# A change to a kernel

A Trainium2 kernel in raw Bass. Each change is traced through the code before it is run; then its result is given, and at the end why.

## The inputs

From the reference program:

~~~python
D_MODEL = 1024
BATCH = 1
SEQ = 512
DEPTH = 1
HEAD_DIM = 64
ATTN_SCALE = HEAD_DIM ** -0.5
SWA_Q_HEADS = 8
SWA_KV_HEADS = 2
SWA_GROUP = SWA_Q_HEADS // SWA_KV_HEADS
SWA_WINDOW = 128
SWA_BLOCK = 128
MOBA_HEADS = 8
MOBA_BLOCK = 256
MOBA_TOPK = 3
MOBA_Q_CHUNK = 32
NUM_BUCKETS = 32
MAX_EXACT = NUM_BUCKETS // 2
MAX_DISTANCE = 2048
N_ATTN_HEADS = SWA_Q_HEADS + MOBA_HEADS
SWA_Q_W = SWA_Q_HEADS * HEAD_DIM
SWA_KV_W = SWA_KV_HEADS * HEAD_DIM
MOBA_W = MOBA_HEADS * HEAD_DIM
N_BRANCHES = 2
IN_WIDTHS = (SWA_Q_W, SWA_KV_W, SWA_KV_W, MOBA_W, MOBA_W, MOBA_W, D_MODEL, D_MODEL)
IN_TOTAL = SWA_Q_W + 2 * SWA_KV_W + 3 * MOBA_W + N_BRANCHES * D_MODEL
D_FF = 4 * D_MODEL
N_MOD = 6
RMS_EPS = 1e-6
DEPTH_2 = 2
CHUNK = 64
N_A = DEPTH_2 // 2
N_B = DEPTH_2 - N_A
CONV_WIDTH = 3
N_HEADS = 16
HEAD_DIM_2 = D_MODEL // N_HEADS
D_FF_2 = -(-8 * D_MODEL // (3 * 256)) * 256
Q_BLOCK = 128
LN_EPS = 1e-5
DEEPNORM_ALPHA = (2.0 * DEPTH_2) ** 0.25
def setup_inputs(seed=0):
    out = dict(first_inputs(seed))
    for name, value in second_inputs(seed + 1).items():
        if name != "x":
            out[name + "_2"] = value
    return out
def setup_inputs(seed=0):
    import zlib
    import numpy as np
    out = dict(_drawn_inputs(seed))
    spreads = {}
    factors = {'norm1_g': 8.0,
     'norm2_g': 3.367,
     'attn_sinks': 64.0,
     'final_g': 2.922,
     'b_ada_2': 4.093,
     'w_ada_kv_2': 2.913,
     'b_ada_kv_2': 8.0,
     'w_k_2': 5.517,
     'w_f_2': 8.0,
     'b_f_2': 8.0,
     'attn_w_q_2': 5.52}
    for name, (base, spread) in spreads.items():
        noise = np.random.default_rng([zlib.crc32(name.encode()), seed]).standard_normal(out[name].shape)
        drawn = base * np.exp(spread * noise) if base else spread * noise
        out[name] = __import__('jax').numpy.asarray(drawn.astype(out[name].dtype))
    for name, factor in factors.items():
        out[name] = (out[name] * factor).astype(out[name].dtype)
    return out
~~~

## The kernel

This version passes the check below. Parts that the changes do not touch are left out, as marked.

~~~python
import math
from contextlib import ExitStack
import numpy as np
import concourse.bass as bass
from concourse import mybir
F = mybir.dt.float32
R = mybir.dt.float32r
ALU = mybir.AluOpType
ACT = mybir.ActivationFunctionType
P = 128
T = 512
D = 1024
# ... lines 13 to 53 left out
class Signal:
    def __init__(self, sem):
        self.sem, self.n, self.at = sem, 0, {}
# ... lines 57 to 59 left out
    def also(self, *event, by=1):
        assert self.at.setdefault(event, self.n) == self.n, event
        return by
class Waits:
    def __init__(self, eng, counting):
        self.eng, self.counting, self.met = eng, counting, {}
    def wait_ge(self, signal, *event):
        if self.counting:
            return
        value = signal.at[event]
        if value > self.met.get(signal.sem.name, 0):
            self.met[signal.sem.name] = value
            self.eng.wait_ge(signal.sem, value)
# ... lines 73 to 82 left out
def plan_b(w, c0):
    SLOTS.append(("B", w, 0, c0))
def plan_ffn2(l):
    for f in range(5):
        if f == 4:
            plan_b(f"gate{l}", 2560)
            plan_b(f"up{l}", 2560)
            SLOTS.append(("C", f"down{l}", 2560, 0))
# ... lines 91 to 121 left out
AT_FOX = len(SLOTS)
for _g in range(4):
    plan_b("w_k_2", 256 * _g)
    plan_b("w_v_2", 256 * _g)
AT_O = len(SLOTS)
for _g in range(4):
    plan_b("attn_w_o_2", 256 * _g)
AT_LAST = len(SLOTS)
plan_ffn2(1)
PIECED = set(range(4, 12)) | set(range(AT_FOX + 3, AT_O + 2)) | {
    s + 1 for s in (AT_MLP, AT_CONV, AT_FFN, AT_Q, AT_LAST)}
SEQ = {"causal": ["v0", "t2", "v1", "t3", "+t0", "v2", "+t1", "v3"],
       "swa": ["v0", "v1", "+t0", "v2", "v3", "+t1"]}
LEAD = {"causal": [8, 8, 8, 9, 10, 11, 12, 12], "swa": [10, 11, 12, 12, 12, 13]}
NORM = {"causal": 1, "swa": 0}
OFF = {"causal": [0, 128, 384, 768], "swa": [0, 128, 384, 640]}
TGROUPS = {"causal": [[0], [1], [2], [3]], "swa": [[0, 1], [2, 3]]}
TBASE = {"causal": [0, 512, 896, 1152], "swa": [0, 256, 512, 768]}
TNEED = {"causal": [0, 1, 2, 3], "swa": [0, 0, 1, 1]}
TBLOCKS = {"causal": {j: list(range(j, 4)) for j in range(4)}, "swa": {0: [0, 1], 1: [1, 2], 2: [2, 3], 3: [3]}}
def job_units(job):
    kind, slot = job
    if kind == "o":
        yield ("idle",)
        yield ("take", slot)
        for i in range(2):
            for kt in range(5):
                yield ("unit", job, i, kt)
        return
    yield ("take", slot)
    for i in range(2):
        for u in range(8):
            yield ("unit", job, i, u)
        yield ("evac", job, i)
def attention_steps(kinds, jobs, quota, first):
    steps, pieces = [], []
    n_heads = len(kinds)
    def one_unit():
        for job in jobs:
            for step in job_units(job):
                if step[0] == "take":
                    while pieces:
                        steps.append(pieces.pop(0))
                    steps.append(step)
                    if step[1] + 1 in PIECED and step[1] + 1 >= first:
                        pieces.extend(("piece", step[1] + 1, c) for c in range(4))
                elif step[0] == "evac":
                    steps.append(step)
                else:
                    steps.append(step)
                    yield
    units = one_unit()
    def fill(n):
        for _ in range(n):
            next(units, None)
            if pieces:
                steps.append(pieces.pop(0))
    started, tiled = [0], [0]
    def start(n):
        while started[0] < min(n, n_heads):
            steps.append(("start", started[0]))
            started[0] += 1
    def tiles(n):
        while tiled[0] < min(n, 4 * n_heads):
            steps.append(("score", tiled[0] // 4, tiled[0] % 4))
            tiled[0] += 1
            start(tiled[0] // 4 + 2)
    start(2)
    for n in range(8):
        tiles(n + 1)
        fill(1)
    steps.append(("norm", 0))
    fill(1)
    for g in (0, 1):
        steps.append(("t", 0, g))
        fill(1)
    for n, kind in enumerate(kinds):
        nxt = n + 1 < n_heads
        seq = SEQ[kind]
        extra = max(0, quota[n] - len(seq))
# ... lines 202 to 207 stand in the diff
                steps.append((step[1], n + 1, int(step[2])))
# ... lines 209 to 214 stand in the diff
    return steps
JOBS1 = [("qb0", 3), ("qb1", 4), ("k1", 5), ("v1", 6), ("k0", 7), ("v0", 8), ("g0", 9), ("g1", 10)]
STEPS1 = attention_steps(["swa"] * 8 + ["causal"] * 8, JOBS1, [8] * 16, 4)
JOBS2 = [(f"f{w}{g}", AT_FOX + 2 * g + (w == "v")) for g in (1, 2, 3) for w in "kv"] + [("o", AT_O)]
STEPS2 = attention_steps(["causal"] * 16, JOBS2, [8] * 12 + [3] * 4, AT_FOX + 3)
ADA = []
def plan_ada(name, row0, nrows, col0, which):
    ADA.extend((name, row0 + r, col0 + r // P, which) for r in range(0, nrows, 256))
plan_ada("ada_t", 0, 2048, 0, 0)
ADA_STREAM = len(ADA)
plan_ada("ada_t", 2048, 4096, 16, 0)
plan_ada("ada2_0", 0, 6144, 48, 1)
plan_ada("adakv_t", 0, 2048, 144, 1)
plan_ada("ada2_1", 0, 6144, 96, 1)
ADA_OF = {j[2]: n for n, j in enumerate(ADA)}
def ada_columns(col0, n):
    return [ADA_OF[c] for c in range(col0, col0 + n, 2)]
ADA_PARTS = [("branch", AT_BRANCH, AT_MLP - 4, AT_MLP, 1.25, 2), ("mlp", AT_MLP, AT_MLP + 24, AT_CONV, 1.25, 3),
             ("conv", AT_CONV, AT_CONV + 10, AT_FFN, 0.6, 3), ("ffn", AT_FFN, len(SLOTS), AT_FFN + 27, 0.9, 3)]
ADA_SUMS, ADA_LOADS, ADA_REST, ADA_BUF = {}, {}, {}, {}
def stream_ada():
    nxt = ADA_STREAM
    for name, first, hold, end, rate, nbuf in ADA_PARTS:
        credit, pending, base = 0, [], nxt
        for n in range(first, end):
            credit += rate
            k = min(int(credit), len(pending))
            credit %= 1
            ADA_SUMS[n], pending = pending[:k], pending[k:]
            ADA_LOADS[n] = []
            while n < hold and len(pending) < nbuf and nxt < len(ADA):
                ADA_BUF[nxt] = (name, (nxt - base) % nbuf)
                ADA_LOADS[n].append(nxt)
                pending.append(nxt)
                nxt += 1
        ADA_REST[name] = pending
    assert nxt == len(ADA), nxt
stream_ada()
for _j in range(ADA_STREAM):
    ADA_BUF[_j] = ("start", _j % 3)
def build(nc, a, out_t, scratch):
    with ExitStack() as ctx:
        names = [0]
        def sb(stack, shape, dt):
            names[0] += 1
            return stack.enter_context(nc.sbuf_tensor(f"t{names[0]}", [P] + shape, dt))
        psum = [ctx.enter_context(nc.psum_tensor(f"ps{i}", [P, T], F)) for i in range(8)]
        x_t = sb(ctx, [KT, T], F)
        raw = sb(ctx, [NRAW, 2048], F)
        WH = sb(ctx, [NW, 2048], R)
        WL = sb(ctx, [NW, 2048], R)
        H_t = sb(ctx, [2, KT, T], R)
        csb = [sb(ctx, [D], F) for _ in range(2)]
        vec = sb(ctx, [NV], F)
        mods = sb(ctx, [160], F)
        cst = sb(ctx, [2 * P + 16], F)
        cols = sb(ctx, [64], F)
        stat = sb(ctx, [2, 5, 4], F)
        small = sb(ctx, [32], F)
        wfr = sb(ctx, [P], F)
        ada_mem, norm_mem = {}, {}
        def norm_memory(stack):
            m = [sb(stack, [T], F)[:, :] for _ in range(6)]
            return dict(acc=m[0], rs=m[1], sq=m[2:4], tm=m[4:6], s=m[4], dsum=m[5])
        with ExitStack() as ph:
            ada_mem["start"] = [sb(ph, [2048], F)[:, :] for _ in range(3)]
            norm_mem["n1"] = norm_memory(ph)
            tb33 = sb(ph, [16], F)
            hot = sb(ph, [1024], F)
            rrow = sb(ph, [1024], F)
        with ExitStack() as outer:
            Qa = sb(outer, [2, 4, T], R)
            Qb = sb(outer, [2, 4, T], R)
            sg_b = [sb(outer, [T], F)[:, :] for _ in range(4)]
            with ExitStack() as ph:
                KV1 = [sb(ph, [6144], R) for _ in range(2)]
                pt1 = sb(ph, [2, 1280], R)
            with ExitStack() as ph:
                MG = sb(ph, [2, KT, T], R)
                m_b = [sb(ph, [T], F)[:, :] for _ in range(4)]
# ... lines 295 to 411 left out
        def group_blocks(kind, g):
            out = []
            for j in TGROUPS[kind][g]:
                for i in TBLOCKS[kind][j]:
                    out.append((i, OFF[kind][i] + (j if kind == "causal" else j - max(0, i - 1)) * P))
# ... lines 417 to 432 left out
        d_cols, d_ada, d_lo, d_evac, x_res, d_norm, d_soft, d_fox = signals(
            "dve_columns dve_ada_sum dve_lo_half dve_evacuated residual_added dve_norm_step dve_softmax_step dve_forget")
# ... lines 435 to 451 left out
        def program_pe(pe, on):
# ... lines 453 to 460 left out
                    on.wait_ge(signal, *event)
            def mm3(o, wh, wl, xh, xl, first, last):
                pe.matmul(o, wh, xh, start=first, stop=False)
                pe.matmul(o, wh, xl, start=False, stop=False)
                return pe.matmul(o, wl, xh, start=False, stop=last)
            def of_h(site):
                return lambda k: (HH[0][:, k, :], HH[1][:, k, :], [(d_lo, (site, k))])
            def of_tile(t, name, *more):
                return lambda k: (t[:, 0, k, :], t[:, 1, k, :], [(d_lo, (name, *more, k))])
            def gemm_a(w, r0, c0, nslots, src, bset, key, frees, last="i", mid=None, first=None):
                for s in range(nslots):
                    n = take("A", w, r0 + 512 * s, c0)
                    slot_lo(on, n)
                    hi, lo = slot_view(WH, n), slot_view(WL, n)
                    final = s == nslots - 1
                    def tile(i, kt, begin, end):
                        xh, xl, ready = src(kt)
                        for signal, event in ready:
                            on.wait_ge(signal, *event)
                        if kt == 0:
                            claim(4 * bset + i)
                        c = blocks[i]
                        return mm3(psum[4 * bset + i][:, :], hi[:, kt % 4, c], lo[:, kt % 4, c], xh, xl, begin, end)
                    ks = range(4 * s, 4 * s + 4)
                    if final and last == "i":
                        for i in range(4):
                            for kt in ks:
                                ins = tile(i, kt, kt == 0, kt == ks[3])
                            ins.then_inc(mm.sem, mm.up(*key, i))
                            if i == 3:
                                mm.also("slot", n)
                            freed[4 * bset + i] = frees(i)
                            if i == 1 and mid:
                                mid()
                    else:
                        for kt in ks:
                            for i in range(4):
                                ins = tile(i, kt, kt == 0, final and kt == ks[3])
                                if final and kt == ks[3]:
                                    ins.then_inc(mm.sem, mm.up(*key, i))
                                    freed[4 * bset + i] = frees(i)
                            if kt == 0 and first:
                                first()
                        if not final:
                            ins.then_inc(mm.sem, mm.up("slot", n))
                        else:
                            mm.also("slot", n)
            def norm_shift(site, spare, x0):
                claim(spare)
                on.wait_ge(x_res, *x0)
                pe.matmul(psum[spare][:, :], ones, X[0], start=True, stop=True).then_inc(mm.sem, mm.up(site, "shift"))
                freed[spare] = [(a_norm, (site, "shift"))]
            def norm_finish(site, layer, acc, rs_last):
                m = norm_mem[site]
                q, d, r = psum[3], psum[7], psum[5]
                claim(3)
                on.wait_ge(acc, "acc", site, 7)
                if layer:
                    on.wait_ge(p_sum, "dsum", site, 7)
                for i, c in enumerate(blocks):
                    ins = pe.matmul(q[:, i:i + 1], m["acc"][:, c], ones[:, 0:1], start=True, stop=True)
                if layer:
                    for i, c in enumerate(blocks):
                        ins = pe.matmul(q[:, 4 + i:5 + i], m["dsum"][:, c], ones[:, 0:1], start=True, stop=True)
                ins.then_inc(mm.sem, mm.up(site, "sums"))
                freed[3] = [(a_norm, (site, "root"))]
                if layer:
                    claim(7)
                    pe.matmul(d[:, :], ones, m["dsum"], start=True, stop=True).then_inc(mm.sem, mm.up(site, "mean"))
                    freed[7] = [(d_norm, (site, "centred", 7))]
                claim(5)
                for i, c in enumerate(blocks):
                    on.wait_ge(d_norm, site, "diag", i)
                    ins = pe.matmul(r[:, c], ones, m["rs"][:, c], start=True, stop=True)
                ins.then_inc(mm.sem, mm.up(site, "rs"))
                freed[5] = [(d_norm, (site, rs_last, 7))]
            def score(st, h, i, bank):
                hd = heads[st][h]
                k0, _, N = score_span(hd, i)
                tok, kr = blocks[i], slice(k0, k0 + N)
# ... lines 541 to 546 stand in the diff
                    on.wait_ge(p_zero, "zero", st, hd["zero"])
                o = psum[bank][:, 0:N]
                pe.matmul(o, hd["q"][0][:, tok], hd["k"][0][:, kr], start=True, stop=False)
                pe.matmul(o, hd["q"][1][:, tok], hd["k"][0][:, kr], start=False, stop=False)
                ins = pe.matmul(o, hd["q"][0][:, tok], hd["k"][1][:, kr], start=False, stop=st == 1)
                if st == 2:
                    on.wait_ge(p_fox, "af", h)
                    on.wait_ge(a_gate, "bf")
                    ins = pe.matmul(o, AFr[h % 2][:, tok], BF[:, kr], start=False, stop=True)
                ins.then_inc(mm.sem, mm.up("score", st, h, i))
                freed[bank] = [(d_soft, ("top", st, h, i))]
            def transposes(st, h, g, bank):
                hd = heads[st][h]
                claim(bank)
                for n, (i, col) in enumerate(group_blocks(hd["kind"], g)):
                    if i == 3:
                        on.wait_ge(a_exp, "scaled", st, h, 3)
                    else:
                        on.wait_ge(d_soft, "scaled", st, h, i)
                    ins = pe.transpose(psum[bank][:, blocks[n]], sp_b[h % 2][:, col:col + P], ident)
                ins.then_inc(mm.sem, mm.up("turned", st, h, g))
                freed[bank] = [(d_lo, ("pt", st, h, g))]
            def weighted(st, h, j):
                hd = heads[st][h]
                kind, bank = hd["kind"], 4 + h % 2
                n, b0 = len(TBLOCKS[kind][j]) * P, TBASE[kind][j]
                if j == 0:
                    claim(bank)
                    for event in hd["vt"]:
                        on.wait_ge(d_lo, *event)
                on.wait_ge(d_lo, "pt", st, h, TNEED[kind][j])
                o = psum[bank][:, j * P:j * P + n]
                ph, pl = pts[st][:, 0, b0:b0 + n], pts[st][:, 1, b0:b0 + n]
                vh, vl = hd["v"](j)
                pe.matmul(o, vh, ph, start=j == 0, stop=False, skip_group_check=True)
                pe.matmul(o, vh, pl, start=False, stop=False, skip_group_check=True)
                pe.matmul(o, vl, ph, start=False, stop=j == 3, skip_group_check=True).then_inc(mm.sem, mm.up("sum", st, h, j))
                if j == 3:
                    freed[bank] = [(d_lo, ("out", st, h))]
            def job_frees(name, i):
                if name in ("qa0", "qa1", "qb0", "qb1"):
                    return [(d_lo, (name[:2], 2 * int(name[2]) + i))]
                if name == "kva":
                    return [(a_evac, ("vt",))] if i else [(d_lo, ("ka", 1))]
                if name[0] == "g":
                    return [(a_evac, ("gate", 2 * int(name[1]) + i))]
                if name[-2] == "k":
                    return [(d_lo, (name, 2 * i + 1))]
                return [(d_lo, (name, i))]
            def job_unit(name, n, i, u, bank, site):
                hi, lo = slot_view(WH, n), slot_view(WL, n)
                if u == 0:
                    slot_lo(on, n)
                    claim(bank)
                if name[-2:-1] == "v" and name != "kva":
                    half, tok = u // 4, blocks[2 * i + u // 4]
                    o = psum[bank][:, 256 * half:256 * half + 256]
                    for kt in (2 * (u % 4), 2 * (u % 4) + 1):
                        on.wait_ge(d_lo, site, kt)
                        ins = mm3(o, HH[0][:, kt, tok], HH[1][:, kt, tok], hi[:, kt, :], lo[:, kt, :], kt == 0, kt == 7)
                else:
                    on.wait_ge(d_lo, site, u)
                    ins = mm3(psum[bank][:, :], hi[:, u, blocks[i]], lo[:, u, blocks[i]], HH[0][:, u, :], HH[1][:, u, :],
                              u == 0, u == 7)
                if u == 7:
                    ins.then_inc(mm.sem, mm.up("job", n, i))
                    freed[bank] = job_frees(name, i)
                    if i == 1:
                        mm.also("slot", n)
            def o_unit(n, k, kt, bank):
                if kt == 0:
                    slot_lo(on, n)
                    claim(bank)
                for h in (2 * kt, 2 * kt + 1):
                    on.wait_ge(d_lo, "out", 2, h)
                c = blocks[k % 2]
                return mm3(psum[bank][:, :], slot_view(WH, n)[:, kt, c], slot_view(WL, n)[:, kt, c], Q2[:, 0, kt, :],
                           Q2[:, 1, kt, :], kt == 0, kt == 7)
            def o_tile(n, k, kts, bank):
                for kt in kts:
# ... lines 627 to 632 left out
            def attention(st, site, tiles_done, turns_done):
                tile, turn, scored = [tiles_done], [turns_done], [0]
                for step in stage_steps[st]:
                    what = step[0]
                    if what == "take":
# ... lines 638 to 640 left out
                    elif what == "unit":
# ... lines 642 to 647 left out
                    elif what == "score":
                        score(st, step[1], step[2], scored[0] % 2)
                        scored[0] += 1
                    elif what == "t":
                        transposes(st, step[1], step[2], 2 + turn[0] % 2)
                        turn[0] += 1
                    elif what == "v":
# ... lines 655 to 717 left out
            def ffn2(l, site, AC, h, spare):
                def act_of(n):
                    return lambda k: (AC[n % 2][:, 0, k % 4, :], AC[n % 2][:, 1, k % 4, :], [(d_lo, ("act2", l, n, k % 4))])
                for f in range(5):
                    if f == 4:
                        for w, b0, signal, what in (("gate", 0, a_evac, "gt"), ("up", 2, d_evac, "up")):
# ... lines 724 to 726 left out
                            for i in range(2):
# ... lines 728 to 731 left out
                                ins.then_inc(mm.sem, mm.up(what, l, 4, i))
                                freed[b0 + i] = [(signal, (what, l, 4, i))]
# ... lines 734 to 800 left out
        def kv_free(on, name):
            if name in ("k0", "v0"):
                on.wait_ge(mm, "sum", 1, 7, 3)
            elif name in ("fk0", "fv0"):
                on.wait_ge(mm, "end", "q")
            elif name in ("fk1", "fv1"):
# ... lines 807 to 809 left out
            elif name in ("fk2", "fv2", "fk3", "fv3"):
# ... lines 811 to 851 left out
        HIDDEN = {c: at for at, c in enumerate(chunks())}
        def program_act(act, on):
# ... lines 854 to 888 left out
                on.wait_ge(mm, site, "shift")
                act.activation(norm_mem[site]["s"], psum[spare][:, :], ACT.Copy, scale=8.0).then_inc(
                    a_norm.sem, a_norm.up(site, "shift"))
            def modulate(site, name, k, src, A, B, fold, dst):
                bufs, order = norm_buffers(site), HALVES[site]
                at = order.index((name, k))
                b = bufs[at % len(bufs)]
                on.wait_ge(d_cols, *fold)
                on.wait_ge(d_norm, site, "times", k)
                if at >= len(bufs):
                    on.wait_ge(d_lo, *order[at - len(bufs)])
                act.activation(b, src, ACT.Identity, bias=B[:, k:k + 1], scale=A[:, k:k + 1]).then_inc(
                    a_norm.sem, a_norm.up(site, "mod", name, k))
                on.wait_ge(a_norm, site, "mod", name, k)
                if name in H_FREE:
                    on.wait_ge(mm, H_FREE[name])
                act.activation(dst[0][:, k, :], b, ACT.Copy).then_inc(a_hi.sem, a_hi.up(name, k))
            def next_piece(k):
                if slot[0] + 1 in PIECED and 1 <= k <= 4:
                    piece(slot[0] + 1, k - 1)
            def normed(site, name, A, B, fold, src=None):
                for k in range(KT):
                    modulate(site, name, k, src[k % 2] if src else X[k], A, B, fold, HALVES_OF.get(name, HH))
                    if name != "h5":
                        next_piece(k)
            def queries(name, t, bank, *event):
                on.wait_ge(mm, *event)
                act.activation(of_queries(name)[:, 0, t, :], psum[bank][:, :], ACT.Copy, scale=QSCALE).then_inc(
                    a_hi.sem, a_hi.up(name, t))
            def keys(name, bank, n, i):
                on.wait_ge(mm, "job", n, i)
                for k, src, hi, lo in halves_of_keys(name, bank, i):
                    act.activation(hi, src, ACT.Copy).then_inc(a_hi.sem, a_hi.up(name, k))
            def evacuate(name, n, i, bank):
                if name[0] == "q":
                    queries(name[:2], 2 * int(name[2]) + i, bank, "job", n, i)
                elif name[0] == "g":
                    k = 2 * int(name[1]) + i
                    on.wait_ge(mm, "job", n, i)
                    act.activation(sg_b[k], psum[bank][:, :], ACT.Copy).then_inc(a_evac.sem, a_evac.up("gate", k))
                elif name[-2] == "k":
                    kv_free(on, name)
                    keys(name, bank, n, i)
                else:
                    kv_free(on, name)
                    on.wait_ge(mm, "job", n, i)
                    src, hi, lo = places_of_values(name, bank, i)
                    act.activation(hi, src, ACT.Copy).then_inc(a_hi.sem, a_hi.up(name, i))
            def exponentials(st, h, i):
                mx, neg, sm, es, rs = stats(h)
                on.wait_ge(d_soft, "neg", st, h, i)
                act.activation(prob(st, h, i), prob(st, h, i), ACT.Exp, bias=neg[:, i:i + 1],
                               accum_out=sm[:, i:i + 1]).then_inc(a_exp.sem, a_exp.up("exp", st, h, i))
                if i == 3 and heads[st][h]["sink"] is not None:
                    on.wait_ge(sink_in, "landed")
                    act.activation(es, neg, ACT.Exp, bias=heads[st][h]["sink"]).then_inc(a_exp.sem, a_exp.up("sink", st, h))
            def attention(st, tiles_done, turns_done):
                tile, turn = tiles_done, turns_done
                for step in stage_steps[st]:
                    what = step[0]
                    if what == "take":
                        slot[0] += 1
                    elif what == "piece":
                        piece(step[1], step[2])
                    elif what == "evac":
                        (name, n), i = step[1:]
                        evacuate(name, n, i, 6 + tile % 2)
                        tile += 1
                    elif what == "score":
                        exponentials(st, step[1], step[2])
                    elif what == "norm":
                        h = step[1]
                        on.wait_ge(a_exp, "exp", st, h, 3)
                        on.wait_ge(d_soft, "recip", st, h)
                        act.activation(prob(st, h, 3), prob(st, h, 3), ACT.Copy, scale=stats(h)[4][:, 3:4]).then_inc(
                            a_exp.sem, a_exp.up("scaled", st, h, 3))
                    elif what == "t":
                        h, g = step[1:]
                        src, hi, lo = weights_turned(st, h, g, 2 + turn % 2)
                        turn += 1
# ... lines 969 to 975 stand in the diff
                        on.wait_ge(mm, "sum", st, h, 3)
                        act.activation(hd["q"][0][r, :], psum[4 + h % 2][r, :], ACT.Copy).then_inc(
                            a_hi.sem, a_hi.up("out", st, h))
            on.wait_ge(c_in[0], "landed")
            act.activation(ada_mem["start"][0][:, 0:D], csb[0][:, :], ACT.Sigmoid).then_inc(a_norm.sem, a_norm.up("silu", 0))
            for i, (c0, n) in enumerate(((0, 512), (512, 128), (640, 384))):
                on.wait_ge(mm, "row", i)
                act.activation(rrow[0:16, c0:c0 + n], psum[i][0:16, 0:n], ACT.Copy).then_inc(a_evac.sem, a_evac.up("row", i))
            on.wait_ge(d_cols, "eps")
            for k in range(KT):
                square("n1", k, x_in[k // 4], "landed")
            root("n1", False, rmse)
            convert(0)
            normed("n1", "h1", cA, cB, ("fold", "h1"), norm_mem["n1"]["tm"])
            at_end("act", 0, a_hi)
            take(1)
            stage_end(on, 0, "pe", "dve", "pool")
            on.wait_ge(rows_out, "stored")
            for n in range(2):
                for i in range(2):
                    evacuate(f"qa{n}", n, i, 6 + i)
                take(1)
            keys("ka", 6, 2, 0)
            on.wait_ge(mm, "job", 2, 1)
            on.wait_ge(d_norm, "n1", "times", 7)
            act.activation(vt_b, psum[7][:, :], ACT.Copy).then_inc(a_evac.sem, a_evac.up("vt"))
            on.wait_ge(mm, "vt")
            act.activation(v_view(KV1[0])[:, 0, :, 0:P], psum[2][:, :].rearrange("p (t n) -> p t n", t=4), ACT.Copy).then_inc(
                a_hi.sem, a_hi.up("va", 0))
            attention(1, 6, 1)
            at_end("act", 1, a_hi)
            def merged(k):
                on.wait_ge(p_ew, "merged", k)
                act.activation(MG[:, 0, k, :], m_b[k % 4], ACT.Copy).then_inc(a_hi.sem, a_hi.up("mg", k))
            for hf in range(2):
                if hf:
                    take(2)
                    for i in range(4):
                        on.wait_ge(mm, "ga", 1, i)
                        on.wait_ge(d_evac, "yb", 0, i)
                        act.activation(sg_b[i], psum[i][:, :], ACT.Sigmoid).then_inc(a_evac.sem, a_evac.up("ga", 1, i))
                else:
                    for i in range(4):
                        on.wait_ge(a_evac, "gate", i)
                        act.activation(sg_b[i], sg_b[i], ACT.Sigmoid).then_inc(a_evac.sem, a_evac.up("ga", 0, i))
                take(1)
                take(2)
                for i in range(4):
                    on.wait_ge(mm, "gb", hf, i)
                    on.wait_ge(d_evac, "ya", hf, i)
                    act.activation(sg_b[i], psum[i][:, :], ACT.Sigmoid).then_inc(a_evac.sem, a_evac.up("gb", hf, i))
                take(1)
                for i in range(1, 4):
                    merged(4 * hf + i - 1)
                merged(4 * hf + 3)
            for hf in range(2):
                take(2)
                for i in range(4):
                    square("n2", 4 * hf + i, x_res, "wo", 4 * hf + i)
            root("n2", False, rmse)
            normed("n2", "h2", cA, cB, ("fold", "h2"), norm_mem["n2"]["tm"])
            at_end("act", 2, a_hi)
            stage_end(on, 2, "pe", "dve", "pool")
            for f in range(8):
                take(2)
                for i in range(4):
                    on.wait_ge(mm, "mi", f, i)
                    if f:
                        on.wait_ge(d_lo, "act", f - 1, i)
                    act.activation(f3_b[i], psum[i][:, :], ACT.Relu).then_inc(a_evac.sem, a_evac.up("mi", f, i))
                    if f >= 2:
                        on.wait_ge(mm, "used", "act", f - 2)
                    on.wait_ge(p_ew, "squared", f, i)
                    act.activation(AC3[f % 2][:, 0, i, :], f3_b[i], ACT.Copy).then_inc(a_hi.sem, a_hi.up("act", f, i))
                if f == 0:
                    on.wait_ge(c_in[1], "landed")
                    act.activation(norm_mem["n3"]["acc"], csb[1][:, 0:T], ACT.Sigmoid)
                    act.activation(norm_mem["n3"]["rs"], csb[1][:, T:D], ACT.Sigmoid).then_inc(
                        a_norm.sem, a_norm.up("silu", 1))
                for hf in range(2):
# ... lines 1056 to 1087 left out
            def ffn2(l, site, AC, spare, g_b, f_b):
                def gates(n, width, bank0):
                    for i in range(width):
                        at = HIDDEN[n, i]
                        on.wait_ge(mm, "gt", l, n, i)
                        if at >= 4:
                            on.wait_ge(d_evac, "up", l, *chunks()[at - 4])
                        act.activation(g_b[at % 4], psum[bank0 + i][:, :], ACT.Silu).then_inc(
# ... lines 1096 to 1191 left out
        def program_dve(dve, on):
# ... lines 1193 to 1286 left out
                        dst = X[k]
                        on.wait_ge(*x_before(k))
                    if layer:
                        dve.tensor_tensor(X[k], X[k], psum[7][:, :], ALU.subtract).then_inc(
                            d_norm.sem, d_norm.up(site, "centred", k))
                        on.wait_ge(d_norm, site, "centred", k)
                    dve.tensor_tensor(dst, X[k], psum[5][:, :], ALU.mult).then_inc(
                        d_norm.sem, d_norm.up(site, "times", k))
                    if name and k:
                        low(site, name, k - 1)
                if name:
                    low(site, name, KT - 1)
            def low_half(lo, src, hi, *event):
                on.wait_ge(a_hi, *event)
                dve.tensor_tensor(lo, src, hi.bitcast(F), ALU.subtract).then_inc(d_lo.sem, d_lo.up(*event))
            def queries(name, t, bank):
                Q = of_queries(name)
                on.wait_ge(a_hi, name, t)
                dve.scalar_tensor_tensor(out=Q[:, 1, t, :], in0=psum[bank][:, :], scalar=QSCALE, in1=Q[:, 0, t, :].bitcast(F),
                                         op0=ALU.mult, op1=ALU.subtract).then_inc(d_lo.sem, d_lo.up(name, t))
            def keys(name, bank, i):
                for k, src, hi, lo in halves_of_keys(name, bank, i):
                    low_half(lo, src, hi, name, k)
            def evacuate(name, i, bank):
                if name[0] == "q":
                    queries(name[:2], 2 * int(name[2]) + i, bank)
                elif name[0] == "g":
                    pass
                elif name[-2] == "k":
                    keys(name, bank, i)
                else:
                    src, hi, lo = places_of_values(name, bank, i)
                    low_half(lo, src, hi, name, i)
            def score(st, h, i, bank):
                hd = heads[st][h]
                mx, neg, sm, es, rs = stats(h)
                n = score_span(hd, i)[1]
                if st == 1:
                    on.wait_ge(bias_in[h % 2], "landed", h)
                else:
                    on.wait_ge(mask_in, "landed")
                if h >= 2:
                    on.wait_ge(mm, "turned", st, h - 2, len(TGROUPS[heads[st][h - 2]["kind"]]) - 1)
                on.wait_ge(mm, "score", st, h, i)
                dve.tensor_tensor_reduce(out=prob(st, h, i), in0=psum[bank][:, 0:n], in1=bias_of(st, h, i), scale=1.0,
                                         scalar=LOW, op0=ALU.add, op1=ALU.max, accum_out=mx[:, i:i + 1]).then_inc(
                    d_soft.sem, d_soft.up("top", st, h, i))
                on.wait_ge(d_soft, "top", st, h, i)
                on.wait_ge(sink_in, "landed")
                dve.tensor_scalar(neg[:, i:i + 1], mx[:, i:i + 1], hd["sink"] if hd["sink"] is not None else LOW, -1.0,
                                  ALU.max, ALU.mult).then_inc(d_soft.sem, d_soft.up("neg", st, h, i))
            def normalise(st, h):
                mx, neg, sm, es, rs = stats(h)
                if heads[st][h]["sink"] is not None:
                    on.wait_ge(a_exp, "sink", st, h)
                    dve.tensor_tensor(sm, sm, es, ALU.add).then_inc(d_soft.sem, d_soft.up("total", st, h))
                    on.wait_ge(d_soft, "total", st, h)
                on.wait_ge(a_exp, "exp", st, h, 3)
                dve.reciprocal(rs, sm).then_inc(d_soft.sem, d_soft.up("recip", st, h))
                on.wait_ge(d_soft, "recip", st, h)
                for i in range(3):
                    dve.tensor_scalar(prob(st, h, i), prob(st, h, i), rs[:, i:i + 1], 1.0, ALU.mult, ALU.mult).then_inc(
                        d_soft.sem, d_soft.up("scaled", st, h, i))
            def attention(st, tiles_done, turns_done):
                tile, turn, scored = tiles_done, turns_done, 0
                for step in stage_steps[st]:
                    what = step[0]
                    if what == "take":
                        slot[0] += 1
                    elif what == "evac":
                        (name, n), i = step[1:]
                        evacuate(name, i, 6 + tile % 2)
                        tile += 1
                    elif what == "score":
                        score(st, step[1], step[2], scored % 2)
                        scored += 1
                    elif what == "norm":
                        normalise(st, step[1])
                    elif what == "t":
                        h, g = step[1:]
# ... lines 1367 to 1373 stand in the diff
                        low_half(hd["q"][1][r, :], psum[4 + h % 2][r, :], hd["q"][0][r, :], "out", st, h)
            for i, v in enumerate((0.0, RMS_EPS, LN_EPS)):
                ins = dve.memset(cols[:, i:i + 1], v)
            ins.then_inc(d_cols.sem, d_cols.up("eps"))
            silu(0, ada_mem["start"][0])
            dve.memset(tb33[32:33, :], NEG).then_inc(d_cols.sem, d_cols.up("neg"))
            for j in range(6):
                ada_sum(j)
            diagonal("n1", False)
            for j in (6, 7):
                ada_sum(j)
            mod_bias(0, 16, VCOL["ada_b"])
            convert(0)
            fold("h1", cA, cB, 0, 1, vec8("norm1_g"), None, 0)
            normed("n1", "h1", tm=norm_mem["n1"]["tm"])
            at_end("dve", 0, d_lo)
            take(1)
            for n in range(2):
                for i in range(2):
                    evacuate(f"qa{n}", i, 6 + i)
                take(1)
            keys("ka", 6, 0)
            vv = v_view(KV1[0])
            low_half(vv[:, 1, :, 0:P], psum[2][:, :].rearrange("p (t n) -> p t n", t=4), vv[:, 0, :, 0:P], "va", 0)
            attention(1, 6, 1)
            at_end("dve", 1, d_lo)
            def merged(k):
                low_half(MG[:, 1, k, :], m_b[k % 4], MG[:, 0, k, :], "mg", k)
            for hf in range(2):
                if hf:
                    take(2)
                take(1)
                for i in range(4):
                    on.wait_ge(a_evac, "ga", hf, i)
                    on.wait_ge(mm, "ya", hf, i)
                    if hf:
                        on.wait_ge(d_lo, "mg", i)
                    dve.tensor_tensor(m_b[i], psum[4 + i][:, :], sg_b[i], ALU.mult).then_inc(
                        d_evac.sem, d_evac.up("ya", hf, i))
                take(2)
                take(1)
                for i in range(4):
                    on.wait_ge(a_evac, "gb", hf, i)
                    on.wait_ge(mm, "yb", hf, i)
                    if hf or i >= 2:
                        on.wait_ge(p_ew, "merged", 4 * hf + i - 2)
                    dve.tensor_tensor(y_b[i % 2], psum[4 + i][:, :], sg_b[i], ALU.mult).then_inc(
                        d_evac.sem, d_evac.up("yb", hf, i))
                    if i:
                        merged(4 * hf + i - 1)
                merged(4 * hf + 3)
            mod_bias(16, 8, VCOL["ada_b"] + 16)
            for hf in range(2):
                if hf:
                    mod_bias(24, 16, VCOL["ada_b"] + 24)
                    fold("h2", cA, cB, 3, 4, vec8("norm2_g"), None, 24)
                take(2)
                for i in range(4):
                    k = 4 * hf + i
                    residual(k, k, mcol(2, k), 16, ("wo", hf, i), x_in[2 + hf], "landed").then_inc(x_res.sem, x_res.up("wo", k))
                    if k >= 2:
                        add("n2", k - 1)
            add("n2", 7)
            diagonal("n2", False)
            normed("n2", "h2", tm=norm_mem["n2"]["tm"])
            for j in ADA_REST["branch"]:
                ada_sum(j)
            at_end("dve", 2, d_ada if ADA_REST["branch"] else d_lo)
            for f in range(8):
                end = f == 7
                take(2)
                for i in range(4):
                    low_half(AC3[f % 2][:, 1, i, :], f3_b[i], AC3[f % 2][:, 0, i, :], "act", f, i)
                if f == 0:
                    silu(1, norm_mem["n3"]["acc"], norm_mem["n3"]["rs"])
                if end:
                    mod_bias(48, 48, VCOL["b_ada_2"])
                    on.wait_ge(vec_in, "landed")
                    dve.tensor_scalar(cC, vec8("final_g"), ALPHA, None, ALU.mult)
                    dve.memset(cD, 0.0).then_inc(d_cols.sem, d_cols.up("x", "n3"))
# ... lines 1454 to 1514 left out
            def ffn2(l, site, AC, f_b, mod, x_before, before):
                V = 6 + 6 * l
                def ups(n, width, bank0):
                    for i in range(width):
                        at = HIDDEN[n, i]
                        b = f_b[at % len(f_b)]
                        on.wait_ge(a_evac, "gt", l, n, i)
                        on.wait_ge(mm, "up", l, n, i)
                        if at >= len(f_b):
                            on.wait_ge(a_hi, "act2", l, *chunks()[at - len(f_b)])
                        dve.tensor_tensor(b, psum[bank0 + i][:, :], (g5_b, g7_b)[l][at % 4], ALU.mult).then_inc(
                            d_evac.sem, d_evac.up("up", l, n, i))
                        low_half(AC[n % 2][:, 1, i, :], b, AC[n % 2][:, 0, i, :], "act2", l, n, i)
                def down(n, k, bank):
                    if n == 0:
                        last = (p_x, x_before, k)
                    elif n == 5 and k:
# ... lines 1532 to 1634 left out
        def program_pool(pool, on):
# ... lines 1636 to 1700 left out
            def attention(st):
                for step in stage_steps[st]:
                    what = step[0]
                    if what == "take":
                        slot[0] += 1
                    elif what == "piece":
                        piece(step[1], step[2])
                    elif what == "start":
# ... lines 1709 to 1826 left out
        def program_sp(sp, on):
# ... lines 1828 to 1837 left out
            def ada_load(j):
# ... lines 1839 to 1844 left out
                elif j == 0:
# ... lines 1846 to 1976 left out
~~~

## The check

Each version is built for the chip and then run in the instruction-level simulator with its race detector on. The run must end, and the outputs must be finite and agree with the reference within bounds. A version can fail by a data race, a semaphore race, a deadlock, NaN or inf, wrong values, a read of memory that it has not written, or a refusal by the build. The simulator fills memory that was never written with NaN and refuses most reads of bytes that still belong to an earlier tile. The race detector takes semaphore waits and drains, with what follows from them, as order. Queue order serves between TensorE's matmuls and transposes, except in the row-tile case below; on another engine it does not order a compute instruction's write after an earlier compute instruction's read, whatever the distance. It also counts as data races, when nothing orders them, two engines on one PSUM bank and 32-partition quadrant, reads included; two matmuls from different row tiles of one tiling mode into one bank and quadrant; and two Pool instructions in which different Q7 cores both read or both write the same 16 partitions, the cores being counted from each operand's start partition. A wait on an engine's compute instruction covers its earlier compute instructions. Most reads of SBUF or PSUM bytes last written under another tensor's name are refused, padding included.

## Change 1, to the kernel above

~~~diff
--- before.py
+++ after.py
@@ -202,6 +202,8 @@
         for at, step in enumerate(seq):
             if at == NORM[kind] and nxt:
                 steps.append(("norm", n + 1))
+            if at == 2 and n:
+                steps.append(("out", n - 1))
             if step[0] != "+":
                 steps.append((step[0], n, int(step[1])))
             elif nxt:
@@ -209,6 +211,7 @@
             lead = LEAD[kind][at]
             tiles(4 * n + (lead if nxt and kinds[n + 1] == kind else min(lead, 12)))
             fill(2 if at < extra else (1 if at < quota[n] else 0))
+    steps.append(("out", n_heads - 1))
     for _ in units:
         pass
     steps.extend(pieces)
@@ -541,6 +544,8 @@
                 claim(bank)
                 on.wait_ge(d_lo, *hd["qt"])
                 on.wait_ge(d_lo, *hd["kt"])
+                if st == 1 and 4 <= h < 8:
+                    on.wait_ge(d_lo, "out", 1, h - 4)
                 if (st, hd["zero"]) == (2, 0):
                     on.wait_ge(d_evac, "zero", 2, 0)
                 else:
@@ -969,7 +974,7 @@
                         on.wait_ge(mm, "turned", st, h, g)
                         turned_free(on, st, h, g)
                         act.activation(hi, src, ACT.Copy).then_inc(a_hi.sem, a_hi.up("pt", st, h, g))
-                    elif what == "v" and step[2] == 3:
+                    elif what == "out":
                         h = step[1]
                         hd = heads[st][h]
                         r = slice(hd["r0"], hd["r0"] + 64)
@@ -1367,7 +1372,7 @@
                         src, hi, lo = weights_turned(st, h, g, 2 + turn % 2)
                         turn += 1
                         low_half(lo, src, hi, "pt", st, h, g)
-                    elif what == "v" and step[2] == 3:
+                    elif what == "out":
                         h = step[1]
                         hd = heads[st][h]
                         r = slice(hd["r0"], hd["r0"] + 64)
~~~

### Trace

1. Hunks in order.
 - Step list: at `at == 2` of head n it inserts `("out", n - 1)`.
 - After the loop it appends `("out", n_heads - 1)`.
 - PE `score`: for stage 1, heads 4 to 7, a new wait on `d_lo` event `("out", 1, h - 4)`.
 - ACT: the copy from `psum[4 + h % 2]` into `hd["q"][0][r, :]` moves from `v` with j = 3 to `out`.
 - DVE: `low_half` into `hd["q"][1][r, :]` moves the same way.

2. Is each `out` emitted exactly once? n = 0 emits none, n = 1 emits out 0, n = 8 emits out 7, n = 15 emits out 14, and the tail emits out 15. Both sequences have more than two entries (8 causal, 6 swa). The 16 events per stage that `freed` names therefore all exist, and ACT and DVE walk the same list.

3. PSUM banks 4 and 5: can PE overwrite a head before its late evacuation? v0 of head n goes to bank 4 + n%2, while out n-1 reads the other bank. The next user of head n-1's bank is v0 of head n+1, listed after out n-1. Its `claim(bank)` waits on `freed[bank] = [(d_lo, ("out", st, h))]`, and that DVE instruction follows `on.wait_ge(a_hi, *event)`, so both reads are covered. PE writes the other bank meanwhile, which is no bank conflict.

4. Query tile reuse, swa. Scores read all 128 rows of `hd["q"]`, while `out` overwrites 64 rows of it. The head table is left out; the new wait implies that h and h+4 share a tile. Run of h = 0: out 0 sits at n = 1, at = 2, before v2. Tiles emitted: n = 1, at = 1 gives 4 + 11 = 15 (tiles 0 to 14); at = 2 gives 16 (tile 15); at = 5 gives 17, so tile 16 = head 4 tile 0. Its claim covers only the top of tile 14, which precedes out 0 on DVE, so that claim no longer orders the write before the read. The added `on.wait_ge(d_lo, "out", 1, h - 4)` does, and ACT's high half comes with it through `a_hi`.

5. Could that wait hang? For h = 4 it stands at n = 1, at = 5, after out 0 in the common list. For h = 7, tile 28 comes at n = 4, at = 5 (16 + 13 = 29), after out 3 at n = 4, at = 2. Out h needs `mm` event `("sum", 1, h, 3)`, issued by PE earlier still. The printed order gives no cycle.

6. Causal heads. If the partner is h+1, its scores are all emitted by n = h, at = 0 (4h + 8 tiles), before v3 of h. ACT's wait on `("sum", st, h, 3)` covers them, since the Trainium skill's TensorE page says matmuls start and complete in program order. Were the partner h+4, tile 4h+16 comes at n = h+2, at = 3; its claim uses tile 4h+14's top, emitted at n = h+1, at = 5, after out h at at = 2. That is ordered as well.

7. Which waits moved away? ACT used to wait for sum n,3 at v3. Does writing `pts` at t2 of head n+1 (at = 1, before out n) lose its guard against v2 of head n reading it? The body of `turned_free` is left out, but `on.wait_ge(mm, "turned", st, h, g)` waits on a transpose that PE issues after v3 of n, so the earlier sums are covered. Swa's `+t1` follows v3 likewise. DVE's low half follows ACT's through `a_hi`.

8. Stage 2 `o` units wait on out 2kt and 2kt+1, up to head 9. Units: 11 before head 0, then 8 a head, against 96 from the k/v jobs; these run out at n = 10, at = 4. Then idle at at = 5, kt = 0 at 6, kt = 1 at 7. kt = 4 comes at n = 11, at = 2, long after out 9 at n = 10, at = 2. No unit waits for a later list entry.

9. Stage end: stage 1 has 128 units and 139 fills, so no evacuation follows out 15. It remains the last `a_hi` and `d_lo` work before `at_end`. `kv_free` for k0 and v0 keeps its own wait on `("sum", 1, 7, 3)`.

10. PE and Pool branches for an unknown step are partly left out; the printed chains show none that would take `out`. Operands are unchanged and so stay legal.

11. Forecast: no fault found. The riskiest access is head h+4's score reading rows that out h now writes late; the added `d_lo` wait closes it. Remaining doubt lies in the left-out head table and branches.

Verdict before the run: it passes the check (chance of passing: 89 in 100).

### Result

The version passed the check. It also gave the right result on a Trainium2 chip.

## Why change 1 passed

A near version failed with a data race:

~~~text
RaceCondition: Single-core race (core 0)
READ(t27) without proper synchronization with prior op WRITE(t27) which is Activation instruction #78, but this READ is only synchronized with Activation instructions through #74.
Prior Instruction I-10682 : ACT Activation out=[dt.float32r@t27_set:[[4096, 64], [1, 512]]] in=[dt.float32@ps4_set:[[512, 64], [1, 512]], 0, 1, 0] func=ActivationFunctionType.Copy  update:S[act_hi_half]++1
[cut]
~~~

From that version to this one:

~~~diff
--- before.py
+++ after.py
@@ -545,4 +545,6 @@
                 on.wait_ge(d_lo, *hd["qt"])
                 on.wait_ge(d_lo, *hd["kt"])
+                if st == 1 and 4 <= h < 8:
+                    on.wait_ge(d_lo, "out", 1, h - 4)
                 if (st, hd["zero"]) == (2, 0):
                     on.wait_ge(d_evac, "zero", 2, 0)
~~~

The riskiest place is the stage 1 query tile. `out` overwrites 64 rows of it, and a later head's scores read it. The change moves out 0 from v3 of head 0 to n = 1, `at == 2`. Tile 16, head 4's first, is emitted at n = 1, `at` 5. Its `claim(bank)` waits for the top of tile 14, the previous tile in that bank, emitted at n = 1, `at` 1. Before the change, DVE's low half of out 0 stood ahead of that top. `low_half` waits on `a_hi`, so the claim covered ACT's copy as well. Afterwards the top comes first and covers neither. The line that restores the order is `on.wait_ge(d_lo, "out", 1, h - 4)`.

The near version differs only by lacking that wait. Its message names an ACT Copy from ps4 into 64 rows of t27, with a READ synchronized only through ACT #74, not #78. That is an even head's `out` copy. The reader is cut off; likely it is a score of the head four later, since the wait added there removed the race. The deciding rule comes from the check: only semaphore waits and drains, with what follows from them, order ACT against PE.

Banks 4 and 5 stay safe through `freed[bank] = [(d_lo, ("out", st, h))]`.

The trace in hindsight. The forecast was right. Step 4 decided it: 4 + 11 = 15 tiles, then 16, then 17, so tile 16 leans on tile 14's top, which now precedes out 0. Recounted: tile 28 at n = 4, `at` 5 (16 + 13 = 29); 11 + 8 × 16 = 139 fills against 128 units; 96 - 11 = 85 units, ending at n = 10, `at` 4.

Steps 4 and 6 rested on the left-out head table, step 7 partly on the body of `turned_free`, and step 10 on branches not printed. The near version's race supports the pairing of h with h + 4 in the swa heads, and the pass settles that unknown `out` steps do no harm in the simulator. The causal pairing stays unprinted.

To carry over. When an in-place write is moved later in a shared step list, check each later reader of those bytes for a wait that covered the write only because a subsequent instruction on the same engine was awaited. Here the bank claim lost that cover and a direct wait on the write's own event replaced it.
